# A change to a kernel

A Trainium2 kernel in Tile. Each change is traced through the code before it is run; then its result is given, and at the end why.

## The inputs

From the reference program:

~~~python
D_MODEL = 1024
BATCH = 1
SEQ = 1024
DEPTH = 1
ATT_HEADS = 8
ATT_KV_HEADS = 2
ATT_HEAD_DIM = 64
ATT_GROUP = ATT_HEADS // ATT_KV_HEADS
ATT_Q_DIM = ATT_HEADS * ATT_HEAD_DIM
ATT_KV_DIM = ATT_KV_HEADS * ATT_HEAD_DIM
WINDOW = 128
ATT_BLOCK = 128
ROPE_DIM = ATT_HEAD_DIM // 4
ROPE_THETA = 500000.0
GLA_HEADS = 4
GLA_KEY_DIM = D_MODEL // 2
GLA_VAL_DIM = D_MODEL
GLA_DK = GLA_KEY_DIM // GLA_HEADS
GLA_DV = GLA_VAL_DIM // GLA_HEADS
GLA_GATE_RANK = 16
GLA_GATE_NORM = 16.0
GLA_CHUNK = 64
N_EXPERTS = 16
EXPERT_FF = D_MODEL
CAPACITY_FACTOR = 2
PLE_DIM = 256
EPS = 1e-6
IN_SIZES = (ATT_Q_DIM, ATT_KV_DIM, ATT_KV_DIM,
            GLA_KEY_DIM, GLA_KEY_DIM, GLA_VAL_DIM, GLA_VAL_DIM,
            GLA_GATE_RANK, GLA_GATE_RANK, D_MODEL, D_MODEL)
IN_DIM = ATT_Q_DIM + 2 * ATT_KV_DIM + 2 * GLA_KEY_DIM + 2 * GLA_VAL_DIM + 2 * GLA_GATE_RANK + 2 * D_MODEL
kernel_name = "hybrid_swa_gla_ecmoe_block"
_drawn_inputs = setup_inputs
def setup_inputs(seed: int = 0) -> dict:
    key = jax.random.key(seed)
    ks = jax.random.split(key, 32)
    f32 = jnp.float32
    L, D = DEPTH, D_MODEL
    def w(k, shape, fan_in):
        return jax.random.normal(k, shape, f32) * (fan_in ** -0.5)
    def gain(k, shape):
        return 1.0 + 0.1 * jax.random.normal(k, shape, f32)
    x = jax.random.normal(ks[0], (BATCH, SEQ, D), f32)
    p = jax.random.normal(ks[1], (L, BATCH, SEQ, PLE_DIM), f32)
    offsets = jax.random.randint(ks[2], (BATCH, 1), 0, 1024, dtype=jnp.int32)
    positions = jnp.arange(SEQ, dtype=jnp.int32)[None, :] + offsets
    return {
        "x": x,
        "p": p,
        "positions": positions,
        "norm_mix": gain(ks[3], (L, D)),
        "w_in": w(ks[4], (L, D, IN_DIM), D),
        "gla_gate_up_fwd": w(ks[5], (L, GLA_GATE_RANK, GLA_KEY_DIM), GLA_GATE_RANK),
        "gla_gate_bias_fwd": 1.0 + 0.5 * jax.random.normal(ks[6], (L, GLA_KEY_DIM), f32),
        "gla_gate_up_bwd": w(ks[7], (L, GLA_GATE_RANK, GLA_KEY_DIM), GLA_GATE_RANK),
        "gla_gate_bias_bwd": 1.0 + 0.5 * jax.random.normal(ks[8], (L, GLA_KEY_DIM), f32),
        "attn_sink": 0.5 * jax.random.normal(ks[9], (L, ATT_HEADS), f32),
        "gla_norm": gain(ks[10], (L, GLA_VAL_DIM)),
        "w_branch_attn": w(ks[11], (L, ATT_Q_DIM, D), ATT_Q_DIM),
        "w_branch_gla": w(ks[12], (L, GLA_VAL_DIM, D), GLA_VAL_DIM),
        "w_out": w(ks[13], (L, D, D), D),
        "norm_ffn": gain(ks[14], (L, D)),
        "w_router": w(ks[15], (L, D, N_EXPERTS), D),
        "w_exp_gate": w(ks[16], (L, N_EXPERTS, D, EXPERT_FF), D),
        "w_exp_up": w(ks[17], (L, N_EXPERTS, D, EXPERT_FF), D),
        "w_exp_down": w(ks[18], (L, N_EXPERTS, EXPERT_FF, D), EXPERT_FF),
        "norm_ple": gain(ks[19], (L, D)),
        "w_ple_gate": w(ks[20], (L, D, D), D),
        "w_ple": w(ks[21], (L, PLE_DIM, D), PLE_DIM),
        "norm_final": gain(ks[22], (D,)),
    }
def setup_inputs(seed=0):
    import zlib
    import numpy as np
    out = dict(_drawn_inputs(seed))
    spreads = {}
    factors = {'attn_sink': 8.0, 'norm_ple': 3.221}
    for name, (base, spread) in spreads.items():
        noise = np.random.default_rng([zlib.crc32(name.encode()), seed]).standard_normal(out[name].shape)
        drawn = base * np.exp(spread * noise) if base else spread * noise
        out[name] = __import__('jax').numpy.asarray(drawn.astype(out[name].dtype))
    for name, factor in factors.items():
        out[name] = (out[name] * factor).astype(out[name].dtype)
    return out
~~~

## The kernel

This version passes the check below. Parts that the changes do not touch are left out, as marked.

~~~python
import math
from contextlib import ExitStack, contextmanager
from functools import partial
import concourse.bass as bass
import concourse.tile as tile
from concourse import mybir
from concourse._compat import with_exitstack
F32 = mybir.dt.float32
F32R = mybir.dt.float32r
BF16 = mybir.dt.bfloat16
I32 = mybir.dt.int32
U8 = mybir.dt.uint8
# ... lines 13 to 16 left out
X = mybir.AxisListType.X
T = 1024
NT = 8
D = 1024
KC = 8
# ... lines 22 to 26 left out
SIZE = {F32: 4, F32R: 4, I32: 4, BF16: 2, U8: 1}
class Lines:
    def __init__(self, pool, behind=0):
        self.pool, self.behind = pool, behind
    def tile(self, shape, dt, behind=0, **kw):
        n = math.prod(shape[1:])
        if self.behind:
            at = behind // SIZE[dt]
            t = self.pool.tile([shape[0], n + self.behind // SIZE[dt]], dt, **kw)[:, at:at + n]
            return self.shaped(t, shape)
        per = 128 // SIZE[dt]
        if n % per == 0:
            return self.pool.tile(shape, dt, **kw)
        return self.shaped(self.pool.tile([shape[0], -(-n // per) * per], dt, **kw)[:, 0:n], shape)
# ... lines 41 to 46 left out
def lines(pool, behind=0):
    with pool as p:
        yield Lines(p, behind)
# ... lines 50 to 56 left out
):
# ... lines 58 to 64 left out
    def pool(name, bufs=1, side=None, space=None, behind=0):
        kw = {}
        if side:
            kw["side"] = side
        if space is not None:
            kw["space"] = space
        if space != DRAM:
            kw["reuse_waits"] = "tile"
        made = tc.tile_pool(name=name, bufs=bufs, **kw)
        return made if space is not None or name == "small" else lines(made, behind)
    ctx.enter_context(tc.tile_pool(name="edge", bufs=1, side="right")).tile([128, 24], F32, name="edge")
    const = ctx.enter_context(pool("const"))
    small = ctx.enter_context(pool("small", bufs=3))
    ctx.enter_context(tc.tile_pool(name="edge_small", bufs=1)).tile([128, EDGE_SMALL], F32, name="edge_small")
# ... lines 79 to 81 left out
    BUFS = {"mm": 2, "tr": 2, "a": 2, "b": 2}
    def bank(tag="mm"):
        return ps.tile([128, 512], F32, tag=tag, name="ps_" + tag, bufs=BUFS[tag])
    def bcast_row(ap1d, n):
        return bass.AP(tensor=ap1d.tensor, offset=ap1d.offset, ap=[[0, 128], [1, n]])
    in_order, behind = [False], [None]
    def on_pe(ins):
        if in_order[0]:
            if behind[0] is not None:
                tc.add_manual_dep(ins.ins, behind[0].name,
                                  mybir.DependencyInfo(mybir.DependencyClass.NoSync, mybir.DependencyReason.DATA),
                                  reason="program order")
            behind[0] = ins.ins
        return ins
    def matmul(*args, **kw):
        return on_pe(nc.tensor.matmul(*args, **kw))
    def turn(*args):
        return on_pe(nc.tensor.transpose(*args))
    def split(hi, lo, src, eng=nc.vector):
        return nc.scalar.copy(hi, src), eng.tensor_sub(lo, src, hi)
# ... lines 102 to 105 left out
    def rstd_of(ssum, n, n_col=1, sp=None, eng=nc.vector):
        sp = sp or small
        shape = [128, n_col]
        v = sp.tile(shape, F32, name=f"rs_v{n_col}")
        eng.tensor_scalar(v, ssum, 1.0 / n, EPS, op0=ALU.mult, op1=ALU.add)
# ... lines 111 to 113 left out
        eng.tensor_scalar(y.bitcast(I32), t.bitcast(I32), -1.0, float(0x5F3759DF), op0=ALU.mult, op1=ALU.add)
        for c in (-3.0, -12.0, None):
# ... lines 116 to 120 left out
            if c is not None:
                eng.scalar_tensor_tensor(y, t, c, y, op0=ALU.add, op1=ALU.mult)
            else:
                eng.tensor_scalar(t, t, -0.5 / 4096, 1.5 / 16, op0=ALU.mult, op1=ALU.add)
                eng.tensor_mul(y, y, t)
        return y
    ident = const.tile([128, 128], F32, name="ident")
    nc.gpsimd.memset(ident, 1.0)
    nc.gpsimd.affine_select(ident, ident, pattern=[[1, 128]], compare_op=ALU.is_equal,
# ... lines 130 to 135 left out
    aT_h = aT_pool.tile([128, KC, T], F32R, name="aT_h")
    aT_l = aT_pool.tile([128, KC, T], F32R, name="aT_l")
    sinkb = const.tile([128, 8], F32, name="sinkb")
    cols = const.tile([128, 40], F32, name="cols")
    gnorm, nfcol, plcol, posc = cols[:, 0:8], cols[:, 16:24], cols[:, 24:32], cols[:, 32:40]
# ... lines 141 to 143 left out
    def small_constants(tmpc, after, behind):
# ... lines 145 to 149 left out
        nc.scalar.dma_start(sinkb, bcast_row(sink, 8))
# ... lines 151 to 153 left out
        pt = bank("a")
        turn(pt[:, 0:32], gst, ident[0:32, 0:32])
        turn(pt[:, 32:40], posf, ident[0:8, 0:8])
        nc.vector.tensor_copy(cols, pt[:, 0:40])
# ... lines 158 to 160 left out
        with tc.issue_after(behind):
            nc.vector.tensor_copy(identb, ident)
            nc.vector.tensor_scalar(bmask, jp, 0.0, None, op0=ALU.is_lt)
            nc.vector.tensor_scalar(tri, jp, 0.0, None, op0=ALU.is_ge)
            nc.vector.tensor_scalar(nsink, sinkb, -1.0, None, op0=ALU.mult)
    cosT = const.tile([128, 8, 8], F32, name="cosT")
    sinT = const.tile([128, 8, 8], F32, name="sinT")
    iot = const.tile([128, 128], BF16, name="iot")
    nc.gpsimd.iota(iot, pattern=[[1, 128]], base=1, channel_multiplier=0, allow_small_or_imprecise_dtypes=True)
    tok = const.tile([128, NT, 2], BF16, name="tok")
    nc.gpsimd.iota(tok[:, :, 0], pattern=[[128, NT]], base=0, channel_multiplier=0, allow_small_or_imprecise_dtypes=True)
    nc.gpsimd.iota(tok[:, :, 1], pattern=[[0, NT]], base=0, channel_multiplier=1, allow_small_or_imprecise_dtypes=True)
    posT = const.tile([128, NT, NE], BF16, name="posT")
    TOK = 192
    whl = ctx.enter_context(pool("whl", bufs=4, behind=256))
    def piece(loads, kc=KC, n=256, hl=None, cuts=1, eng=nc.vector, behind=0):
        raw = wraw.tile([128, kc, n], F32, tag="raw", name="raw")
        h, l = [(hl or whl).tile([128, kc, n], F32R, tag=x if hl else "hi", name=x, behind=behind)
                for x in ("wh", "wl")]
        for i in range(cuts):
            ks = slice(i * kc // cuts, (i + 1) * kc // cuts)
            for c0, ap in loads:
                nc.sync.dma_start(raw[:, ks, c0:c0 + ap.shape[1]], ap.rearrange("(c p) n -> p c n", p=128)[:, ks])
        for i in range(cuts):
            ks = slice(i * kc // cuts, (i + 1) * kc // cuts)
            split(h[:, ks], l[:, ks], raw[:, ks], eng[i] if type(eng) is tuple else eng)
        return h, l
    def proj_tok(ps_ap, w, t, c0, n):
        tt = slice(t * 128, (t + 1) * 128)
# ... lines 190 to 201 stand in the diff
    sg_d = dram.tile([2, D, T], F32, name="sg_d")
    m1_d = dram.tile([D, T], F32, name="m1_d")
    oT_d = dram.tile([D, T], F32, name="oT_d")
    b_d = dram.tile([4, 4, 128, 512], F32, name="b_d")
# ... lines 206 to 219 stand in the diff
                    nc.gpsimd.dma_start(sg_d[g, r0:r0 + 128, half * 512:half * 512 + 512], s1)
            if type(sg) is not list:
                nc.gpsimd.dma_start(sg_d[g, r0:r0 + 128].rearrange("p (h t) -> p h t", h=2), sg)
    sB = ExitStack()
    qtp = sB.enter_context(pool("qtp", bufs=NT))
    atA = sB.enter_context(pool("atA", bufs=2))
    gp = sB.enter_context(pool("gp"))
    new_sg = lambda: gp.tile([128, 2, 512], F32, tag="sgr", name="sgr", bufs=2)
    kT_h = atA.tile([128, 2, T], F32R, name="kT_h", bufs=1)
    kT_l = atA.tile([128, T], F32R, name="kT_l", bufs=1)
    va = atA.tile([128, NT, 128], F32, name="va", bufs=1)
    identb = atA.tile([128, 128], BF16, name="identb", bufs=1)
    amask = atA.tile([128, 2, 128], BF16, name="amask", bufs=1)
    nc.gpsimd.memset(amask, 0.0)
    nc.gpsimd.affine_select(amask[:, 0], amask[:, 0], pattern=[[1, 128]], compare_op=ALU.is_ge,
                            fill=-1e30, base=0, channel_multiplier=-1)
    nc.gpsimd.affine_select(amask[:, 1], amask[:, 1], pattern=[[-1, 128]], compare_op=ALU.is_ge,
                            fill=-1e30, base=0, channel_multiplier=1)
    nsink = atA.tile([128, 8], F32, name="nsink", bufs=1)
    def rope(dst, t, nh, pre):
        v = dst.rearrange("p (h d) -> p h d", d=64)
        t1, t2 = v[:, :, 0:8], v[:, :, 8:16]
        cs = cosT[:, t].unsqueeze(1).to_broadcast([128, nh, 8])
        sn = sinT[:, t].unsqueeze(1).to_broadcast([128, nh, 8])
        tm = [atA.tile([128, nh, 8], F32, name=f"{pre}{i}", bufs=1) for i in range(4)]
        nc.vector.tensor_tensor(tm[0], t1, cs, op=ALU.mult)
        nc.vector.tensor_tensor(tm[1], t2, sn, op=ALU.mult)
        nc.vector.tensor_tensor(tm[2], t2, cs, op=ALU.mult)
# ... lines 248 to 250 left out
    def kv_tile(t):
        pq = bank("mm")
        proj_tok(pq[:, 0:256], w_kv, t, 0, 256)
        nc.vector.tensor_copy(va[:, t], pq[:, 128:256])
        kt = atA.tile([128, 128], F32, name="kt", bufs=1)
        nc.scalar.copy(kt, pq[:, 0:128])
        rope(kt, t, 2, "rk")
        return kt
    def k_turned(t, kt):
        pt = bank("a")
        tt = slice(t * 128, (t + 1) * 128)
        turn(pt[:, 0:128], kt, ident)
        for g in range(2):
            r, o = [slice(i * 64, i * 64 + 64) for i in (g, 1 - g)]
            nc.scalar.copy(kT_h[r, g, tt], pt[r, 0:128])
            nc.gpsimd.tensor_copy(kT_h[o, g, tt], kT_h[r, g, tt])
            nc.vector.tensor_sub(kT_l[r, tt], pt[r, 0:128], kT_h[r, g, tt])
    qts, qT, w_q = [], {}, []
    def q_proj(t):
        qt = qtp.tile([128, 512], F32, name="qt")
        pq = bank("b")
        for g in range(2):
            proj_tok(pq[:, g * 256:(g + 1) * 256], w_q[g], t, 0, 256)
        nc.scalar.copy(qt.rearrange("p (c g d) -> p g c d", g=2, d=64),
                       pq.rearrange("p (g c d) -> p g c d", g=2, d=64))
        rope(qt, t, 8, "rq")
        qts.append(qt)
    with pool("wqp", behind=256) as wqp, pool("pro", bufs=2) as pro, pool("pro1") as pro1:
# ... lines 279 to 281 left out
        def load_x(t):
            xt = pro.tile([128, D], F32, name="xt", bufs=4)
            nc.sync.dma_start(xt, x[t * 128:(t + 1) * 128])
            xts.append(xt)
        load_x(0)
        nc.sync.dma_start(nmix, bcast_row(norm_mix, D))
        w_kv = piece([(0, w_in[:, C_KA:C_KA + 256])], cuts=2, eng=(nc.vector, nc.gpsimd), behind=TOK)
        load_x(1)
        w_q.append(piece([(0, w_in[:, 0:256])], cuts=2, behind=TOK))
        load_x(2)
        w_q.append(piece([(0, w_in[:, 256:512])], hl=wqp, cuts=2, behind=64))
        load_x(3)
        rs = {}
        def norm_tile(t):
            if t + 4 < NT:
                load_x(t + 4)
            if t in (0, 1, 2, 4, 6):
                grp = range(t, t + (2 if t > 1 else 1))
                for u in grp:
                    junk = pro.tile([128, D], F32, name="a")
                    nc.scalar.activation(junk, xts[u], AF.Square, accum_out=ss[:, u:u + 1])
# ... lines 303 to 308 left out
            else:
                for cs, eng in ((slice(0, 512), nc.vector), (slice(512, D), nc.gpsimd)):
                    eng.tensor_mul(a[:, cs], xts[t][:, cs], nmix[:, cs])
                diag = pro1.tile([128, 128], F32, name="diag")
                made = nc.vector.tensor_scalar(diag, ident, rs[t], None, op0=ALU.mult)
            for g in range(2):
                pt = bank("tr")
                for c in range(4):
                    o, i = slice(c * 128, (c + 1) * 128), slice((g * 4 + c) * 128, (g * 4 + c + 1) * 128)
                    if t:
                        turn(pt[:, o], a[:, i], ident)
# ... lines 320 to 322 left out
                turned = split(aT_h[sl], aT_l[sl], pt.rearrange("p (c t) -> p c t", c=4))[1]
# ... lines 324 to 327 left out
        def rotary():
# ... lines 329 to 336 left out
            nc.vector.tensor_scalar(nrd, ang, 1.0 / (2 * math.pi), MAGIC, op0=ALU.mult, op1=ALU.add)
            nc.vector.tensor_scalar(nrd, nrd, -MAGIC, None, op0=ALU.add)
            for c in (C1, C2, C3):
                nc.vector.scalar_tensor_tensor(ang, nrd, -c, ang, op0=ALU.mult, op1=ALU.add)
            nc.vector.tensor_scalar(ang, ang, 3.1415925, -3.1415925, op0=ALU.min, op1=ALU.max)
            nc.scalar.activation(sinT, ang, AF.Sin)
            nc.scalar.activation(cosT, ang, AF.Sin, scale=0.5)
            nc.vector.tensor_mul(cosT, cosT, cosT)
            nc.vector.tensor_scalar(cosT, cosT, -2.0, 1.0, op0=ALU.mult, op1=ALU.add)
# ... lines 346 to 360 left out
    def z_proj():
        with pool("zw") as zw:
            wz = zw.tile([128, KC, 32], F32, name="wz")
            nc.scalar.dma_start(wz, w_in[:, C_Z:C_Z + 32].rearrange("(c p) n -> p c n", p=128))
            wzp = zw.tile([128, KC, 64], F32R, name="wzp")
            split(wzp[:, :, 0:32], wzp[:, :, 32:64], wz)
            nc.gpsimd.memset(zT[96:128].bitcast(F32), 1.0)
            for half in range(2):
                hs = slice(half * 512, half * 512 + 512)
                pz = bank()
                for k in range(KC):
                    if k:
                        matmul(pz[0:32], wzp[:, k, 0:32], aT_l[:, k, hs], start=False, stop=False)
                    matmul(pz[0:64], wzp[:, k], aT_h[:, k, hs], start=k == 0, stop=k == KC - 1)
                    if k == 0:
                        matmul(pz[0:32], wzp[:, k, 0:32], aT_l[:, k, hs], start=False, stop=False)
                z2 = zw.tile([32, 512], F32, name="z2", bufs=2)
                nc.scalar.copy(z2, pz[32:64])
                z = zw.tile([32, 512], F32, name="z", bufs=2)
                nc.vector.tensor_add(z, z2, pz[0:32])
                nc.scalar.copy(zT[0:32, hs], z)
                nc.gpsimd.tensor_copy(zT[32:64, hs], zT[0:32, hs])
                nc.vector.tensor_sub(zT[64:96, hs], z, zT[0:32, hs])
            U0 = zw.tile([128, 2, 512], F32, name="U0")
            nc.gpsimd.memset(U0, 0.0)
            for d, (up, bias) in enumerate(((up_f, bias_f), (up_b, bias_b))):
                for b in range(3):
                    nc.scalar.dma_start(U0[b * 32 + d * 16:b * 32 + d * 16 + 16, d], up)
                for b in range(2):
                    nc.scalar.dma_start(U0[96 + b:97 + b, d], bias.unsqueeze(0))
            nc.scalar.copy(U, U0)
# ... lines 392 to 398 left out
            nc.vector.tensor_scalar(him, lowm, -1.0, 1.0, op0=ALU.mult, op1=ALU.add)
            nc.vector.tensor_copy(U[32:64], ul[32:64])
            nc.vector.tensor_scalar(ul[96:128], ul[96:128], lowm[96:128], None, op0=ALU.mult)
            nc.vector.scalar_tensor_tensor(U[96:128], U[96:128].bitcast(F32), him[96:128], ul[96:128],
                                           op0=ALU.mult, op1=ALU.add)
    gate_proj(0, 0, new_sg)
    z_proj()
    with pool("lp") as lp:
        one = lp.tile([128, 128], F32, name="one")
        nc.gpsimd.memset(one, 1.0)
        for h in range(4):
            if h:
                gate_proj(0, h, new_sg)
            lt = lp.tile([128, 4, 512], F32, name="lt", bufs=2)
            lm = lp.tile([128, 4, 512], F32, name="lm", bufs=2)
            for u in (3, 2, 1, 0):
                pp = bank("a")
# ... lines 416 to 420 left out
            nc.scalar.activation(lt, lt, AF.Exp, scale=-1.0)
            nc.scalar.activation(lt, lt, AF.Ln, bias=1.0)
            mid = small.tile([128, 4, 2, 2], F32, name="mid")
            for u in (3, 2, 1, 0):
                nc.vector.tensor_sub(lt[:, u], lm[:, u], lt[:, u])
                for c in range(4):
                    ls = slice(c * 128, c * 128 + 128)
                    a, b = lm[:, u, ls], lt[:, u, ls]
                    if c >= 2:
                        a, b = a[:, ::-1], b[:, ::-1]
                    nc.vector.tensor_tensor_scan(a, one, b, 0.0, op0=ALU.mult, op1=ALU.add)
                bc = lm[:, u].rearrange("p (c l) -> p c l", l=128)
                md = mid[:, u].rearrange("p d c -> p (d c)")
                nc.vector.tensor_copy(md, bc[:, :, 63])
                nc.gpsimd.tensor_tensor(bc, bc, md.unsqueeze(2).to_broadcast([128, 4, 128]), op=ALU.subtract)
                nc.gpsimd.dma_start(b_d[h, u], lm[:, u])
            nc.scalar.activation(em[:, h].rearrange("p d (u c) -> p d u c", c=2),
                                 mid.rearrange("p u d c -> p d u c"), AF.Exp, scale=1.0 / 16)
    sU.close()
    ap2 = sB.enter_context(pool("at2", bufs=2))
    def q_tile(t):
        pt = bank("tr")
        for c in range(4):
            turn(pt[:, c * 128:(c + 1) * 128], qts[t][:, c * 128:(c + 1) * 128], ident)
        qhl = ap2.tile([128, 2, 4, 128], F32R, name="qT")
        pt = pt.rearrange("p (c t) -> p c t", c=4)
        for g in range(2):
            r, o = [slice(i * 64, i * 64 + 64) for i in (g, 1 - g)]
            nc.scalar.copy(qhl[r, g], pt[r])
# ... lines 450 to 490 stand in the diff
            rd = small.tile([128, 2, 2], F32, name="rd")
            nc.vector.tensor_add(rd, den, es)
            nc.vector.reciprocal(rd, rd)
            for g in range(2):
# ... lines 495 to 553 stand in the diff
    g2 = sC.enter_context(pool("g2"))
    gnh = g2.tile([128, 8], F32, name="gnh")
    nc.vector.tensor_scalar(gnh, gnorm, 0.5, None, op0=ALU.mult)
    def gla_head(h):
        hc = slice(h * 128, (h + 1) * 128)
        w_v = piece([(0, w_in[:, C_VG + h * 256:C_VG + (h + 1) * 256])], behind=TOK)
        v_h = g2.tile([128, NT, 256], F32R, name="v_h")
        v_l = g1.tile([128, NT, 256], F32R, name="v_l")
        for u in range(4):
            pv = bank().rearrange("p (a n) -> p a n", a=2)
            for a in range(2):
                proj_tok(pv[:, a], w_v, 2 * (3 - u) + a, 0, 256)
            tt = slice(2 * (3 - u), 2 * (3 - u) + 2)
            split(v_h[:, tt], v_l[:, tt], pv)
        w_qk = piece([(0, w_in[:, C_QG + h * 128:C_QG + (h + 1) * 128]),
                      (128, w_in[:, C_KG + h * 128:C_KG + (h + 1) * 128])])
        egm = g2.tile([128, 2, 8], F32, name="egm", bufs=2)
        Q = {}
        def half_qk(half):
            qr = g1.tile([128, 512], F32, name="qr")
            kr = g1.tile([128, 512], F32, name="kr")
            pq = bank()
            proj_T(pq, w_qk, half, 0)
            nc.scalar.mul(qr, pq, 128.0 ** -0.5)
            pk = bank()
            proj_T(pk, w_qk, half, 128)
            nc.scalar.copy(kr, pk)
            return qr, kr
        def quarter(u, qr, kr):
# ... lines 583 to 588 left out
            nc.scalar.activation(ep, bd, AF.Exp, scale=1.0 / 16)
            nc.scalar.activation(en, bd, AF.Exp, scale=-1.0 / 16)
            cs = slice(2 * u, 2 * u + 2)
            epc = ep.rearrange("p d (c l) -> p d c l", l=128)
            nc.vector.tensor_copy(egm[:, 0, cs], epc[:, 0, :, 127])
            nc.vector.tensor_copy(egm[:, 1, cs], epc[:, 1, :, 0])
# ... lines 595 to 598 left out
            split(qf[0], qf[1], ep[:, 0])
            split(qb[0], qb[1], ep[:, 1])
            pt = bank("tr")
            for i in range(4):
                turn(pt[:, i * 128:(i + 1) * 128],
                                    en.rearrange("p d l -> p (d l)")[:, i * 128:(i + 1) * 128], ident)
# ... lines 605 to 607 left out
            split(ktk[0], ktk[1], pt4)
# ... lines 609 to 611 left out
        def state(prev, f, kv):
# ... lines 613 to 615 left out
            else:
                nc.vector.scalar_tensor_tensor(w, prev[0], prev[1], kv, op0=ALU.mult, op1=ALU.add)
# ... lines 618 to 631 left out
        def intra(u):
            ensure(u)
            _, _, ep, en, _ = Q[u]
            pa = bank("a").rearrange("p (d c l) -> p d c l", d=2, c=2)
# ... lines 636 to 640 left out
            nc.scalar.copy(am, pa[:, 0])
# ... lines 642 to 645 left out
            split(amh, aml, am)
            AM[u] = amh, aml
        intra(3)
        for u in (3, 2, 1, 0):
            qf, qb, _, _, ktk = Q[u]
            amh, aml = AM[u]
            po = bank("b").rearrange("p (a n) -> p a n", a=2)
            for j in (1, 0):
# ... lines 654 to 656 left out
                pk = bank("a").rearrange("p (d n) -> p d n", d=2)
                if n > 0:
                    mm3(pk[:, 1], ktk[0][:, 1, j], ktk[1][:, 1, j], v_h[:, n], v_l[:, n], True, True)
                    ensure((n - 1) // 2)
                    f = small.tile([128, 1], F32, name="fb")
                    nc.vector.tensor_mul(f, egm[:, 1, n:n + 1], em[:, h, 1, n - 1:n])
                    st, sp = state(st, f, pk[:, 1])
                if n < 7:
                    mm3(pk[:, 0], ktk[0][:, 0, j], ktk[1][:, 0, j], v_h[:, n], v_l[:, n], True, True)
                    nc.scalar.copy(kvf[:, n], pk[:, 0])
                if j == 0 and u:
                    intra(u - 1)
                mm3(po[:, j], amh[:, j], aml[:, j], v_h[:, n], v_l[:, n], True, old is None)
                if old is not None:
                    mm3(po[:, j], qb[0][:, ls], qb[1][:, ls], old[0], old[1], False, True)
            nc.scalar.copy(oa[:, 2 * u:2 * u + 2], po)
        w_r = piece([(0, w_in[:, C_RG + h * 256:C_RG + (h + 1) * 256])])
        w_g = gate_piece(1, 3) if h == 3 else None
        st, sp = None, None
        for n in range(1, 8):
            f = small.tile([128, 1], F32, name="ff")
            nc.vector.tensor_mul(f, egm[:, 0, n - 1:n], em[:, h, 0, n:n + 1])
            st, sp = state(st, f, kvf[:, n - 1])
            po = bank("b")
            qf = Q[n // 2][0]
            ls = slice((n % 2) * 128, (n % 2) * 128 + 128)
            mm3(po[:, 0:256], qf[0][:, ls], qf[1][:, ls], sp[0], sp[1], True, True)
            nc.vector.tensor_add(oa[:, n], po[:, 0:256], oa[:, n])
        rT = g2.tile([128, 2, T], F32, name="rT")
        for c in range(2):
            for half in range(2):
                pr = bank()
                proj_T(pr, w_r, half, c * 128)
                th = g2.tile([128, 512], F32, name="th")
                nc.scalar.activation(th, pr, AF.Tanh, scale=0.5)
                nc.vector.scalar_tensor_tensor(rT[:, c, half * 512:half * 512 + 512], th, 1.0, pr,
                                               op0=ALU.add, op1=ALU.mult)
        dst = rT if h < 3 else wraw.tile([128, 2, T], F32, tag="raw", name="raw")
        ss = small.tile([128, NT], F32, name="ss8")
        for n in range(NT):
            jk = g2.tile([128, 256], F32, tag="am", name="jk")
            nc.scalar.activation(jk, oa[:, n], AF.Square, accum_out=ss[:, n:n + 1])
# ... lines 699 to 701 left out
        for c in range(2):
            for half in range(2):
                pt = bank("tr")
                for i in range(4):
                    turn(pt[:, i * 128:(i + 1) * 128],
                                        oa[:, half * 4 + i, c * 128:(c + 1) * 128], ident)
                hs = slice(half * 512, half * 512 + 512)
                nc.vector.scalar_tensor_tensor(dst[:, c, hs], pt, gnh[:, 2 * h + c:2 * h + c + 1], rT[:, c, hs],
# ... lines 710 to 723 left out
    def parts(raw, shape, pools, eng=nc.vector):
        hi, lo = [slot(p, shape, F32R) for p in pools]
        nc.scalar.copy(hi, raw)
# ... lines 727 to 737 left out
    def mpiece(w, k0, c0, rawp, pools, eng=nc.vector, gain=None, queue=nc.sync):
        raw = loaded(rawp, (4, 512), w[k0 * 128:(k0 + 4) * 128, c0:c0 + 512], queue)
# ... lines 740 to 748 left out
    def bg_load(q, p):
        return loaded(p, (KC, 256), w_bg[:, q * 256:(q + 1) * 256])
    bg = [parts(bg_load(0, rawX), (KC, 256), LL)]
    oT = []
    for h, rp in enumerate((rawX, wraw, rawX)):
        oT.append(parts(loaded(rp, (2, T), oT_d[h * 256:(h + 1) * 256]), (2, T), AA if h < 2 else (rawB, rawB)))
    after_oT = last_load[0]
    oT.append(parts(oT_last, (2, T), (rawE, rawE)))
    with pool("sgp", bufs=2, side="right") as sgp:
        gate_proj(1, 3, lambda: [sgp.tile([128, 512], F32, name="sgh") for _ in range(2)], w_g)
# ... lines 759 to 762 left out
    mT = [slot(rawC, (KC, 256)) for _ in range(4)]
    for q in range(4):
        if q + 1 < 4:
            bg.append(parts(bg_load(q + 1, wraw if q == 0 else rawX), (KC, 256), LL))
        wh, wl = bg[q]
        rows = slice(q * 256, q * 256 + 256)
        sg2, m12, pms = [], [], {}
        for half in range(2):
            hs = slice(half * 512, half * 512 + 512)
            sg = mg.tile([128, 2, 512], F32, name="sg2")
            m1 = mg.tile([128, 2, 512], F32, name="m1r")
            with tc.issue_after(after_oT):
                nc.sync.dma_start(sg, sg_d[1, rows, hs].rearrange("(c p) t -> p c t", p=128))
                nc.sync.dma_start(m1, m1_d[rows, hs].rearrange("(c p) t -> p c t", p=128))
            sg2.append(sg)
            m12.append(m1)
        groups = [(half, c) for half in range(2) for c in range(2)]
        if q == 0:
            order = [(k, g) for k in range(KC) for g in groups]
        else:
            order = [(k, (half, c)) for half in range(2) for k in range(KC) for c in range(2)]
        for k, (half, c) in order:
            if k == 0:
                pms[half, c] = bank("b" if half else "mm")
            hs = slice(half * 512, half * 512 + 512)
            cs = slice(c * 128, c * 128 + 128)
            mm3(pms[half, c], wh[:, k, cs], wl[:, k, cs], oT[k // 2][0][:, k % 2, hs], oT[k // 2][1][:, k % 2, hs],
                k == 0, k == KC - 1)
            if k == KC - 1:
                sg = sg2[half][:, c]
                nc.vector.scalar_tensor_tensor(sg, sg, 1.0, pms[half, c], op0=ALU.add, op1=ALU.mult)
                for i in range(2):
                    ts = slice(i * 256, i * 256 + 256)
                    nc.vector.tensor_add(mT[2 * half + i][:, 2 * q + c], sg[:, ts], m12[half][:, c, ts])
# ... lines 797 to 810 left out
    wr = o1.tile([128, KC, 32], F32, name="wr")
# ... lines 812 to 814 left out
    for k in range(KC):
# ... lines 816 to 820 left out
    top, b1, b2, part, other = [o1.tile([128, 128], F32, name=x) for x in ("top", "b1", "b2", "part", "other")]
    for z in (*[cand[t] for t in (0, 4, 6, 7)], other):
        nc.gpsimd.memset(z, 0.0)
    def largest(src, dst, n):
        for r in range(n // 8):
            m8 = dst[:, 8 * r:8 * r + 8]
            nc.vector.max(m8, src)
            if r < n // 8 - 1:
                nc.vector.match_replace(out=src, in_to_replace=m8, in_values=src, imm_value=-1.0)
# ... lines 830 to 847 left out
    def beside(src, n, pairs):
        for a, b in pairs:
            nc.vector.tensor_copy(other[a * 32:a * 32 + 16, 0:n], src[b * 32:b * 32 + 16, 0:n])
    def sorted_tiles(t):
# ... lines 852 to 859 left out
        return joined(b1[0:80, 0:2 * n], part[0:80, 0:n], other[0:80, 0:n], b2[0:80, 0:2 * n])
# ... lines 861 to 863 left out
    def four_tiles():
        s = sorted_tiles(0)
        beside(s, 128, ((0, 1), (2, 3)))
        s = merged(s[0:80], other[0:80], slice(0, 80), b2)
        beside(s, 128, ((0, 2),))
        merged(s[0:NE], other[0:NE], slice(0, NE), top)
    def two_tiles():
        s = sorted_tiles(4)
        beside(s, 128, ((0, 2),))
        s = merged(s[0:NE], other[0:NE], slice(0, NE), b2)
        merged(top[0:NE], s, slice(0, NE), top)
    def one_tile(t):
        s = sorted_tiles(t)
        beside(s, 64, ((0, 2),))
        return joined(cand[0][0:NE], s[0:NE, 0:64], other[0:NE, 0:64], top2[0:NE])
    top2 = o1.tile([128, 128], F32, name="top2")
    def msplit(t):
        hl = slot(rawB, (2, KC, 128), F32R)
        split(hl[:, 0], hl[:, 1], mT[t // 2][:, :, t % 2 * 128:t % 2 * 128 + 128])
# ... lines 883 to 886 left out
    def p_turned(raw, pT):
        for g in range(2):
            pt = bank("tr")
            for c in range(4):
                turn(pt[:, c * 128:(c + 1) * 128],
                                    raw[:, 2 * g + c // 2, c % 2 * 128:c % 2 * 128 + 128], ident)
            sl = slice(2 * g, 2 * g + 2)
            split(pT[:, 0, sl], pT[:, 1, sl], pt.rearrange("p (t c k) -> p t c k", t=2, c=2))
    def p_product(pw, pT, wp, i, halves=range(2)):
        for c in halves:
            cc = slice(c * 512, c * 512 + 512)
            po = bank("b")
            for k in range(2):
                mm3(po, pT[:, 0, i, k], pT[:, 1, i, k], wp[0][:, k, cc], wp[1][:, k, cc], k == 0, k == 1)
            nc.scalar.mul(pw[:, i % 2, cc], po, 0.5)
    hts, rss, logits, hl = {}, {}, {}, {0: msplit(0)}
    def w_half(t, c, between):
# ... lines 904 to 911 left out
        po = bank("mm")
        for k in range(KC):
            if k in between:
                between[k]()
            w = wo[k // 4, c]
            mm3(po, mh[:, k], ml[:, k], w[0][:, k % 4], w[1][:, k % 4], k == 0, k == KC - 1)
        cc = slice(c * 512, c * 512 + 512)
        nc.vector.scalar_tensor_tensor(ht[:, cc], po, 0.5, ht[:, cc], op0=ALU.mult, op1=ALU.add)
        if c == 1:
            nc.gpsimd.dma_start(h_d[tt], ht)
            ss = small.tile([128, 1], F32, name="ss")
            junk = o2.tile([128, D], BF16, name="junk", bufs=1)
            nc.scalar.activation(junk, ht, AF.Square, accum_out=ss)
            rss[t] = rstd_of(ss, D)
    hTs = {}
    def h_turned(t):
        hT = hTs[t] = o2.tile([128, KC, 128], F32, name="hT", bufs=1)
        for g in range(2):
            pt = bank("tr")
            for c in range(4):
                turn(pt[:, c * 128:(c + 1) * 128],
                                    hts[t][:, (g * 4 + c) * 128:(g * 4 + c + 1) * 128], ident)
            nc.scalar.copy(hT[:, g * 4:g * 4 + 4], pt.rearrange("p (c t) -> p c t", c=4))
    def router(t):
        hT = hTs[t]
        pl = bank("a")
        for k in range(KC):
# ... lines 939 to 941 left out
        nc.scalar.copy(lg4, pl[:, 0:128])
    def affinities(t):
        rs = rss[t]
        pa = bank("a")
        turn(pa[:, 0:128], logits[t], ident)
        lg = small.tile([128, NE], F32, name="lg")
        nc.vector.tensor_reduce(lg, pa[:, 0:128].rearrange("p (g e) -> p e g", g=4)[:, 0:NE], axis=X, op=ALU.add)
        nmx = small.tile([128, 1], F32, name="nmx1")
        nc.vector.tensor_reduce(nmx, lg, axis=X, op=ALU.max, negate=True)
        nc.vector.tensor_mul(nmx, nmx, rs)
        aff = affA[:, t]
        den = small.tile([128, 1], F32, name="den1")
        nc.scalar.activation(aff, lg, AF.Exp, bias=nmx, scale=rs, accum_out=den)
        rd = small.tile([128, 1], F32, name="rd1")
        nc.vector.reciprocal(rd, den)
        nc.vector.tensor_scalar(aff, aff, rd, None, op0=ALU.mult)
    def aff_turned(t):
        nonlocal placed
        aff, rs = affA[:, t], rss[t]
        pa = bank("a")
        turn(pa[0:NE, 0:128], aff, ident)
        n = 128 // cut[t]
        for q in range(cut[t]):
# ... lines 965 to 967 left out
            else:
                placed = nc.scalar.copy(to, by).ins
# ... lines 970 to 981 left out
    in_order[0] = True
    for t in range(NT):
        was = [{}, {}]
        if t:
            was = [{3: partial(h_turned, t - 1), 6: partial(router, t - 1)},
                   {1: partial(affinities, t - 1), (3 if t > 5 else 7): partial(aff_turned, t - 1)}]
# ... lines 988 to 992 left out
        if t == 5:
            pT = slot(rawC, (2, 4, 2, 128), F32R)
            p_turned(p_raw, pT)
    def p_half(n):
# ... lines 997 to 1000 left out
        p_product(pw, pT, wp, i, (c,))
# ... lines 1002 to 1015 left out
    nc.vector.tensor_reduce(cg[:, 0:1], gtl[:, 0], axis=X, op=ALU.min)
    nc.vector.tensor_scalar(gtl[:, 1], gtl[:, 0], cg[:, 0:1], None, op0=ALU.is_gt)
    nc.vector.tensor_reduce(cg[:, 1:2], gtl[:, 1], axis=X, op=ALU.add)
    pt = bank("a")
    for i in range(2):
        turn(pt[:, i * NE:(i + 1) * NE], cg[:, i:i + 1].to_broadcast([NE, 128]), ident[0:NE, 0:NE])
# ... lines 1022 to 1027 left out
    pr = bank("a")
# ... lines 1029 to 1039 left out
    nc.vector.tensor_tensor(sl1, pr[:, 1], thr[:, 1:2].to_broadcast([128, NT, NE]), op=ALU.add)
    nc.vector.tensor_tensor(sl1, sl1, msk[:, 1], op=ALU.mult)
    nc.vector.tensor_tensor(posT, sl0, sl1, op=ALU.add)
    st = {}
    idxs = eg.tile([128, NE], I32, name="idxs", bufs=1)
    def tokens(e):
# ... lines 1046 to 1048 left out
        pi = bank("a")
# ... lines 1050 to 1052 left out
        ins = nc.vector.tensor_scalar(idx, pi[:, 0:1], pi[:, 1:2], None, op0=ALU.add).ins
        st[e] = dict(idx=idx)
        return ins
    def gather(e):
        xg = st[e]["xg"] = eg.tile([128, TW], F32, name="xg", bufs=1)
        return nc.gpsimd.indirect_dma_start(
            out=xg, out_offset=None, in_=xn_d[:, :],
            in_offset=bass.IndirectOffsetOnAxis(ap=st[e]["idx"][:, 0:1], axis=0)).ins
# ... lines 1061 to 1071 left out
    def turned(src, th, tl, g, tag):
        pt = bank(tag)
        for c in range(4):
            turn(pt[:, c * 128:(c + 1) * 128],
                                      src[:, (g * 4 + c) * 128:(g * 4 + c + 1) * 128], ident)
        return split(th[:, g * 4:g * 4 + 4], tl[:, g * 4:g * 4 + 4], pt.rearrange("p (c t) -> p c t", c=4))
    def quarter_of(po, src, w, q):
# ... lines 1079 to 1081 left out
        hi, lo = [slot(rawE if n % 3 == 2 else whl, (2, D), F32R) for _ in range(2)]
        with ExitStack() as es:
# ... lines 1084 to 1086 left out
            lo_ins[0] = split(hi, lo, raw)[1].ins
# ... lines 1088 to 1095 left out
    def hl_pair(po, name, **kw):
        return [po.tile([128, KC, 128], F32R, name=name + x, **kw) for x in ("_h", "_l")]
# ... lines 1098 to 1101 left out
    def begin(e):
        st[e]["xt"] = hl_pair(e2, "xt")
        col = st[e]["col"] = eg.tile([128, NE + 1], F32, name="col", bufs=NE)
        for g in range(2):
            here, _ = turned(st[e]["xg"], *st[e]["xt"], g, "a")
        with tc.issue_after(here.ins):
            nc.scalar.copy(col, st[e]["xg"][:, D:TW])
    def gate(e, after):
        s = st[e]
        s["hid"] = e2.tile([128, D], F32, name="hid")
        pg = two_banks()
# ... lines 1113 to 1146 left out
    def tokens_of(e, after=None):
# ... lines 1148 to 1150 left out
    def ahead(e):
        if e < NE:
            begin(e)
        if e + 1 < NE:
            gather(e + 1)
# ... lines 1156 to 1167 left out
    in_order[0] = False
# ... lines 1169 to 1174 left out
    pT = next_slot((2, 4, 2, 128), F32R)
# ... lines 1176 to 1185 left out
    def rows(src, t, n=2):
# ... lines 1187 to 1204 left out
        pt = bank("tr")
# ... lines 1206 to 1216 left out
        nc.scalar.activation(junk, ht, AF.Square, accum_out=ss)
# ... lines 1218 to 1221 left out
    def ple(t):
# ... lines 1223 to 1228 left out
        for i, (c0, n) in enumerate(groups):
            po = bank("mm")
            for k in range(KC):
                w = wg[k // 4, c0 // 512]
                ws = slice(c0 % 512, c0 % 512 + n)
                mm3(po[:, 0:n], nT[0][:, k], nT[1][:, k], w[0][:, k % 4, ws], w[1][:, k % 4, ws], k == 0, k == KC - 1)
            cc = slice(c0, c0 + n)
            sg = f2.tile([128, 512], F32, name="sg3")[:, 0:n]
# ... lines 1237 to 1240 left out
        sm = small.tile([128, 1], F32, name="ssm")
# ... lines 1242 to 1258 left out
def kernel(**inputs):
# ... lines 1260 to 1265 left out
    arrays, args = {}, []
    for name in _INS:
        a = _np.ascontiguousarray(inputs[name])
        arrays[f"in_{name}_dram"] = a
        args.append(nc.dram_tensor(f"in_{name}_dram", a.shape, _mybir.dt.from_np(a.dtype), kind="ExternalInput").ap())
    for i, (shape, dtype) in enumerate(_OUTS):
        dt = _mybir.dt.from_np(_np.dtype(dtype))
        args.append(nc.dram_tensor(f"out_{i}_dram", shape, dt, kind="ExternalOutput").ap())
# ... lines 1274 to 1278 left out
~~~

## The check

Each version is built for the chip and then run in the instruction-level simulator with its race detector on. The run must end, and the outputs must be finite and agree with the reference within bounds. A version can fail by a data race, a semaphore race, a deadlock, NaN or inf, wrong values, a read of memory that it has not written, or a refusal by the build. The simulator fills memory that was never written with NaN and refuses most reads of bytes that still belong to an earlier tile. Tile gives a tile its slot at its first write; tiles of one tag take their slots in the order in which the code first writes them, while other ready work may be reordered; a deadlock over slots is found when the kernel is built.

## Change 1, to the kernel above

~~~diff
--- before.py
+++ after.py
@@ -190,12 +190,16 @@
         for k in range(KC):
             mm3(ps_ap, aT_h[:, k, tt], aT_l[:, k, tt], w[0][:, k, c0:c0 + n], w[1][:, k, c0:c0 + n],
                 k == 0, k == KC - 1)
-    def proj_T(ps_ap, w, half, c0, src=None, nk=KC):
+    def proj_T(*args, **kw):
+        for _ in steps_T(*args, **kw):
+            pass
+    def steps_T(ps_ap, w, half, c0, src=None, nk=KC):
         sh, sl = src or (aT_h, aT_l)
         tt = slice(half * 512, half * 512 + 512)
         for k in range(nk):
             mm3(ps_ap, w[0][:, k, c0:c0 + 128], w[1][:, k, c0:c0 + 128], sh[:, k, tt], sl[:, k, tt],
                 k == 0, k == nk - 1)
+            yield
     sZ = ExitStack()
     zp = sZ.enter_context(pool("zp"))
     em = zp.tile([128, 4, 2, 8], F32, name="em")
@@ -206,14 +210,19 @@
     def gate_piece(g, q):
         base = (C_GA, C_GG)[g]
         return piece([(0, w_in[:, base + q * 256: base + (q + 1) * 256])])
-    def gate_proj(g, q, new, w=None, cols=range(2)):
+    def gate_proj(*args, **kw):
+        for _ in gate_steps(*args, **kw):
+            pass
+    def gate_steps(g, q, new, w=None, ahead=None):
         w = w or gate_piece(g, q)
-        for c in cols:
+        for c in range(2):
+            if c and ahead:
+                ahead()
             r0 = (q * 2 + c) * 128
             sg = new()
             for half in range(2):
                 pg = bank("mm")
-                proj_T(pg, w, half, c * 128)
+                yield from steps_T(pg, w, half, c * 128)
                 s1 = sg[half] if type(sg) is list else sg[:, half]
                 nc.scalar.activation(s1, pg, AF.Tanh, scale=0.5)
                 if type(sg) is list:
@@ -450,41 +459,41 @@
             nc.vector.tensor_sub(qhl[o, g], pt[r], qhl[r, g])
         qT[t] = qhl
     atT = {}
-    def attn_block(b):
+    S = {}
+    def around(b):
         lo_b, hi_b = max(0, b - 1), min(NT - 1, b + 1)
-        nk = hi_b - lo_b + 1
-        if b % 4 == 0:
-            atT[b // 4] = (ap2.tile([128, 4, 512], F32R, name="atT_h", bufs=1),
-                           ap2.tile([128, 4, 512], F32R, name="atT_l", bufs=1))
-        ah, al = atT[b // 4]
-        qhl = qT[b]
-        ks = slice(lo_b * 128, (hi_b + 1) * 128)
+        return lo_b, hi_b - lo_b + 1
+    sinks = [v.rearrange("p (g c) -> p g c", g=2) for v in (sinkb, nsink)]
+    def scores(i, c):
+        b, cp = i // 2, i % 2
+        lo_b, nk = around(b)
+        qhl, hc = qT[b], 2 * cp + c
+        ks = slice(lo_b * 128, (lo_b + nk) * 128)
         n = nk * 128
-        sinks = [v.rearrange("p (g c) -> p g c", g=2) for v in (sinkb, nsink)]
-        for cp in range(2):
+        if c == 0:
+            S[i] = ([[None] * 2 for _ in range(2)], small.tile([128, 2, 2], F32, name="nmx"),
+                    small.tile([128, 2, 2], F32, name="den"))
+        sm, nmx, den = S[i]
+        pss = [bank("a") for _ in range(2)]
+        for g in range(2):
+            matmul(pss[g][:, 0:n], qhl[:, g, hc], kT_h[:, g, ks], start=True, stop=False)
+        for g in range(2):
+            r = slice(g * 64, g * 64 + 64)
+            matmul(pss[g][:, 0:n], qhl[r, g, hc], kT_l[r, ks], start=False, stop=False)
+        for g in range(2):
+            if b > 0:
+                matmul(pss[g][:, 0:128], identb, amask[:, 0], start=False, stop=b == NT - 1)
+            if b < NT - 1:
+                matmul(pss[g][:, n - 128:n], identb, amask[:, 1], start=False, stop=True)
+        for g in range(2):
+            sm[g][c] = ap2.tile([128, 384], F32, name="sm", bufs=8)
+            nm = nmx[:, g, c:c + 1]
+            nc.vector.tensor_reduce(nm, pss[g][:, 0:n], axis=X, op=ALU.max, negate=True)
+            nc.vector.tensor_scalar(nm, nm, 0.125, sinks[1][:, g, hc:hc + 1], op0=ALU.mult, op1=ALU.min)
+            nc.scalar.activation(sm[g][c][:, 0:n], pss[g][:, 0:n], AF.Exp, bias=nm, scale=0.125,
+                                 accum_out=den[:, g, c:c + 1])
+        if c == 1:
             cs = slice(2 * cp, 2 * cp + 2)
-            sm = [[ap2.tile([128, 384], F32, name="sm", bufs=6) for _ in range(2)] for _ in range(2)]
-            nmx = small.tile([128, 2, 2], F32, name="nmx")
-            den = small.tile([128, 2, 2], F32, name="den")
-            for c in range(2):
-                hc = 2 * cp + c
-                pss = [bank("a") for _ in range(2)]
-                for g in range(2):
-                    matmul(pss[g][:, 0:n], qhl[:, g, hc], kT_h[:, g, ks], start=True, stop=False)
-                for g in range(2):
-                    r = slice(g * 64, g * 64 + 64)
-                    matmul(pss[g][:, 0:n], qhl[r, g, hc], kT_l[r, ks], start=False, stop=False)
-                for g in range(2):
-                    if b > 0:
-                        matmul(pss[g][:, 0:128], identb, amask[:, 0], start=False, stop=b == NT - 1)
-                    if b < NT - 1:
-                        matmul(pss[g][:, n - 128:n], identb, amask[:, 1], start=False, stop=True)
-                for g in range(2):
-                    nm = nmx[:, g, c:c + 1]
-                    nc.vector.tensor_reduce(nm, pss[g][:, 0:n], axis=X, op=ALU.max, negate=True)
-                    nc.vector.tensor_scalar(nm, nm, 0.125, sinks[1][:, g, hc:hc + 1], op0=ALU.mult, op1=ALU.min)
-                    nc.scalar.activation(sm[g][c][:, 0:n], pss[g][:, 0:n], AF.Exp, bias=nm, scale=0.125,
-                                         accum_out=den[:, g, c:c + 1])
             es = small.tile([128, 2, 2], F32, name="es")
             nc.vector.tensor_add(es, sinks[0][:, :, cs], nmx)
             nc.scalar.activation(es, es, AF.Exp)
@@ -495,59 +504,128 @@
                 for c in range(2):
                     nc.vector.tensor_scalar(sm[g][c][:, 0:n], sm[g][c][:, 0:n], rd[:, g, c:c + 1],
                                             None, op0=ALU.mult)
-            po = bank("b")[:, 0:256]
-            for j in range(nk):
-                pt = bank("tr")
-                for g in range(2):
-                    for c in range(2):
-                        o = (g * 2 + c) * 128
-                        turn(pt[:, o:o + 128], sm[g][c][:, j * 128:(j + 1) * 128], ident)
-                pT = ap2.tile([128, 512], F32, name="PT", bufs=3)
-                nc.scalar.copy(pT, pt)
-                for g in range(2):
-                    r = slice(g * 64, g * 64 + 64)
-                    matmul(po[r], va[:, lo_b + j, r], pT[:, g * 256:g * 256 + 256],
-                                     start=j == 0, stop=j == nk - 1)
-            qs = slice((b % 4) * 128, (b % 4) * 128 + 128)
-            split(ah[:, cs, qs], al[:, cs, qs], po.rearrange("p (c t) -> p c t", c=2))
-    n_m1 = [0]
-    def m1_half(half, q):
+    def weighted(i, between):
+        b, cp = i // 2, i % 2
+        lo_b, nk = around(b)
+        sm = S.pop(i)[0]
+        po = bank("b")[:, 0:256]
+        pTs = {}
+        def sm_turned(j):
+            pt = bank("tr")
+            for g in range(2):
+                for c in range(2):
+                    o = (g * 2 + c) * 128
+                    turn(pt[:, o:o + 128], sm[g][c][:, j * 128:(j + 1) * 128], ident)
+            pTs[j] = ap2.tile([128, 512], F32, name="PT", bufs=3)
+            nc.scalar.copy(pTs[j], pt)
+        sm_turned(0)
+        sm_turned(1)
+        for j in range(nk):
+            between(j)
+            for g in range(2):
+                r = slice(g * 64, g * 64 + 64)
+                matmul(po[r], va[:, lo_b + j, r], pTs[j][:, g * 256:g * 256 + 256], start=j == 0, stop=j == nk - 1)
+            if j + 2 < nk:
+                sm_turned(j + 2)
+        cs = slice(2 * cp, 2 * cp + 2)
+        if b // 4 in atT:
+            at_split(b, cs, po.rearrange("p (c t) -> p c t", c=2))
+        else:
+            if cp == 0:
+                kept[b] = qtp.tile([128, 512], F32, name="qt")
+            nc.scalar.copy(kept[b][:, cp * 256:cp * 256 + 256], po)
+    kept = {}
+    def at_split(b, cs, src):
+        ah, al = atT[b // 4]
+        qs = slice((b % 4) * 128, (b % 4) * 128 + 128)
+        split(ah[:, cs, qs], al[:, cs, qs], src)
+    def at_half(half):
+        atT[half] = (ap2.tile([128, 4, 512], F32R, name="atT_h", bufs=1),
+                     ap2.tile([128, 4, 512], F32R, name="atT_l", bufs=1))
+        for b, v in kept.items():
+            at_split(b, slice(0, 4), v.rearrange("p (c t) -> p c t", c=4))
+    def m1_piece(q):
         wba_v = w_ba.rearrange("(g c d) n -> g d c n", g=2, d=64)
-        hs = slice(half * 512, half * 512 + 512)
         raw = wraw.tile([128, 4, 512], F32, tag="raw", name="raw")
         for g in range(2):
             nc.sync.dma_start(raw[g * 64:(g + 1) * 64], wba_v[g][:, :, q * 512:(q + 1) * 512])
         wh, wl = [whl.tile([128, 4, 512], F32R, tag="hi", name=x) for x in ("wh", "wl")]
         split(wh, wl, raw)
-        for c2 in range(2):
-            n_m1[0] += 1
-            if n_m1[0] % 3:
+        return wh, wl
+    m1_sg, m1_at = [], [0]
+    def m1_gate():
+        n = m1_at[0]
+        if n < 8:
+            half, r0 = n // 4, n % 4 * 256
+            hs = slice(half * 512, half * 512 + 512)
+            if n % 3:
                 sg = gp.tile([128, 2, 512], F32, tag="sgr", name="sgr", bufs=2)
             else:
                 sg = ap2.tile([128, 2, 512], F32, name="sgm", bufs=1)
+            nc.sync.dma_start(sg, sg_d[0, r0:r0 + 256, hs].rearrange("(c p) t -> p c t", p=128))
+            m1_sg.append(sg)
+            m1_at[0] += 1
+    def m1_steps(half, q, w, ahead=None):
+        hs = slice(half * 512, half * 512 + 512)
+        for c2 in range(2):
+            if c2 and ahead:
+                ahead()
+            if m1_at[0] != 4:
+                m1_gate()
+            sg = m1_sg.pop(0)
             rows = slice(q * 512 + c2 * 256, q * 512 + c2 * 256 + 256)
-            nc.sync.dma_start(sg, sg_d[0, rows, hs].rearrange("(c p) t -> p c t", p=128))
             for c in range(2):
                 pm = bank("mm")
-                proj_T(pm, (wh, wl), 0, (c2 * 2 + c) * 128, src=atT[half], nk=4)
+                yield from steps_T(pm, w, 0, (c2 * 2 + c) * 128, src=atT[half], nk=4)
                 nc.vector.scalar_tensor_tensor(sg[:, c], sg[:, c], 1.0, pm, op0=ALU.add, op1=ALU.mult)
             nc.gpsimd.dma_start(m1_d[rows, hs].rearrange("(c p) t -> p c t", p=128), sg)
-    def half_gate(b):
-        if b % 2:
-            half_w[0] = gate_piece(1, b // 2)
-        gate_proj(1, b // 2 if b % 2 else b // 2 - 1, new_sg, half_w[0], (1 - b % 2,))
-    half_w = [None]
+    jobs = [("g", 0), ("g", 1), ("m", 0, 0), ("m", 0, 1), ("g", 2), ("m", 1, 0), ("m", 1, 1)]
+    ws = {}
+    def prepare(n):
+        if n < len(jobs):
+            kind, *at = jobs[n]
+            ws[n] = gate_piece(1, at[0]) if kind == "g" else m1_piece(at[1])
+            if n in (2, 5):
+                m1_gate()
+    def all_steps():
+        for n, (kind, *at) in enumerate(jobs):
+            ahead = partial(prepare, n + 1)
+            yield from gate_steps(1, at[0], new_sg, ws[n], ahead) if kind == "g" else m1_steps(*at, ws[n], ahead)
+    others = all_steps()
+    n_other, first_m1, second = [0], 64, 96
+    def other(n, upto=160):
+        for _ in range(n):
+            if n_other[0] < (upto if 0 in done else first_m1):
+                next(others, None)
+                n_other[0] += 1
+                if n_other[0] == second:
+                    at_half(1)
+    done = set()
+    prepare(0)
+    at_half(0)
+    in_order[0] = True
     q_tile(0)
-    for b in range(NT):
-        if b + 1 < NT:
-            q_tile(b + 1)
-        attn_block(b)
-        if 0 < b < 7:
-            half_gate(b)
-        if b > 5:
-            m1_half(0, b - 6)
-    m1_half(1, 0)
-    m1_half(1, 1)
+    other(1)
+    scores(0, 0)
+    other(3)
+    scores(0, 1)
+    other(2)
+    units = 2 * NT
+    for i in range(units):
+        if i + 1 < units:
+            scores(i + 1, 0)
+            other(4)
+            scores(i + 1, 1)
+        def between(j):
+            other(1, 125)
+            if j == 1 and i % 2 == 0 and i + 2 < units:
+                q_tile(i // 2 + 1)
+        weighted(i, between)
+        if i == NT - 1:
+            done.add(0)
+        other(1, 125)
+    other(160)
+    in_order[0], behind[0] = False, None
     sB.close()
     sC = ExitStack()
     g1 = sC.enter_context(pool("g1"))
~~~

### Trace

1. Hunks in diff order.
- `proj_T` becomes a drain of the generator `steps_T`, one yield per k (PSUM tag "mm").
- `gate_proj` becomes a drain of `gate_steps`. `cols` is dropped, `ahead` is added, and it touches tags "mm", "sgr" and DRAM `sg_d`.
- `attn_block` splits into `scores(i, c)` (tag "a" banks, "sm" with bufs 6 to 8, small "nmx", "den", "es", "rd") and `weighted(i, between)` (tags "b", "tr", "PT", and new "qt" tiles `kept[b]`).
- `at_half` and `at_split` write `atT_h` and `atT_l`, bufs=1.
- `m1_half` becomes `m1_piece`, `m1_gate` and `m1_steps` (tags "raw", "hi", "sgr", "sgm", DRAM `m1_d`).
- `jobs`, `prepare` and `other` form a driver that interleaves steps. `in_order[0] = True` covers the phase.

2. Callers of `gate_proj`. `gate_proj(0, h, new_sg)` and `gate_proj(1, 3, lambda: ..., w_g)` put their arguments into g, q, new, w. No remaining printed caller passes `cols`. Closed.

3. Do the constants match the step counts? A gate job yields 2 c × 2 halves × 8 k = 32. An m job yields 2 c2 × 2 c × 4 k = 16. The running totals are g0 32, g1 64, m00 80, m01 96, g2 128, m10 144, m11 160. So `first_m1` 64, `second` 96 and 160 all fit.

4. Do the `m1_gate` loads pair with their pops? `prepare(2)` loads n=0.
- Job 2 loads n=1 and pops 0, then loads 2 and pops 1.
- Job 3 loads 3 and pops 2, then `m1_at[0] != 4` is false and it pops 3.
- `prepare(5)` loads 4. Job 5 loads 5 and pops 4, then loads 6 and pops 5. Job 6 loads 7 and pops 6, then pops 7.

The rows `n % 4 * 256` equal `q * 512 + c2 * 256`. "sgm" holds n = 0, 3, 6, and each predecessor's store is issued before the next load. For "sgr" in job 4 the order is c=0 tile, load 4, c=1 tile; the c=0 store is issued before the third tile. Closed.

5. "hi" slots (whl bufs=4). A piece takes two, and `prepare(n + 1)` runs halfway through job n, so at most four are live. Job n-1 has issued all its matmuls by then. Closed.

6. With PE in program order, could a bank wait on a later PE instruction? "a": two banks are filled and read inside one `scores` call. "tr": filled and copied inside `sm_turned` or `q_tile`. "b": one `po` is open per `weighted`. "mm": stays open across yields, but only `others` uses it. Every earlier bank's last matmul precedes the new bank's first. The Trainium skill's PSUM page ("PSUM — Partial Sum Buffer") warns that accumulation groups sharing a bank clear each other's bits; these interleaved groups sit in different banks, and `po[r]` for the two g uses different quadrants. Closed.

7. "sm" slots: `scores(i+1, 0)` and `scores(i+1, 1)` add four tiles beside unit i's four, which is 8 of 8. `weighted(i)` then finishes its four before unit i+2. "nmx" and "den" end inside `scores(i, 1)`. The growth is 2 × 1536 = 3072 bytes; the total over all pools cannot be formed from the printed lines.

8. "qT" has bufs=2. `q_tile(i // 2 + 1)` runs at j == 1 of even i: i=0 gives tile 1, used by `scores(2, 0)` in trip 1; i=12 gives tile 7. j == 1 always exists, since nk is 2 or 3. The evicted `qT[b-1]` has had its last scores. "PT" has bufs=3 and at most two are live before `sm_turned(j + 2)`, which follows the matmul of j. Closed.

9. Are atT tiles of half 0 complete before the m steps read them? Until `done` holds 0, `other` stops at 64. `done.add(0)` follows `weighted(7)`, the cp=1 unit of block 3. Step 65 is the first m step. Closed. Replacing them at `second` = 96 is after the last half-0 matmul, so the bufs=1 slot can be released.

10. When exactly does `at_half(1)` fire, and what does `kept` hold then? n_other starts at 1+3+2 = 6. Each trip but the last adds 4 + nk + 1 where no cap binds.
- i=0: 13. i=1: 20 (b=0, nk=2).
- i=2..6 (nk=3, +8 each): 28, 36, 44, 52, 60.
- i=7: 60+4 = 64, the three `between` calls are capped, then `done.add(0)` and one step: 65.
- i=8: 73. i=9: 81. i=10: 89.
- i=11: `other(4)` gives 93; `between(0)` 94, `between(1)` 95, `between(2)` 96.

The cap of 125 does not bind. At 96, `if n_other[0] == second: at_half(1)` runs, inside `weighted(11)`.

11. Unit 11 is b = 5, cp = 1. Its own copy into `kept[5]` stands after the j loop, so it has not been issued. The writers of `kept` so far:
- `weighted(8)` and `weighted(9)` wrote `kept[4]` columns 0:256 and 256:512.
- `weighted(10)`, cp = 0, did `kept[b] = qtp.tile(...)` and copied `po` into `kept[5][:, 0:256]` only.

`at_half(1)` then loops over `kept.items()` and calls `at_split(b, slice(0, 4), v.rearrange("p (c t) -> p c t", c=4))`. For b = 5 this makes `split` read all four c groups, columns 0:512. Columns 256:512 of that tile have no writer.

12. Could anything write those columns first, or could the read be narrower? After `at_half(1)`, `b // 4 in atT` is true, so unit 11 takes the `at_split(b, cs, ...)` branch and never writes `kept[5]`. The slice `slice(0, 4)` is fixed. Closed against the change.

13. What do the bytes hold? "qt" has bufs NT = 8, and `qtp` has already served `qts[0..7]`. The ninth and tenth tiles of the tag, `kept[4]` and `kept[5]`, reuse slots of q tiles already turned. Columns 256:512 of `kept[5]` therefore still belong to an earlier qt tile, so the simulator refuses the read. The later `at_split` of unit 11 overwrites atT columns `cs` = 2:4 with the right product, so final values would have been repaired, but the illegal read comes first.

14. Remaining place: after the phase, `in_order[0], behind[0] = False, None` leaves nothing dangling, and `other(160)` drains the rest up to 160.

15. Weighing. Slots, banks, step counts and load pairing hold. The one fault is fixed by Python-time counts and so is the same on every schedule: step 96 falls within the second unit of block 5, where `kept[5]` is only half written. The forecast is a refused read of another tile's bytes in the `split` of `at_half(1)`.

Verdict before the run: it reads memory that it has not written, or goes out of bounds (chance of passing: 5 in 100).

### Result

The version read memory that it had not written, or went out of bounds.

~~~text
RuntimeError: Attempt to read data for sbuf tensor qt_3382 (id: 368) accessed memory that's potentially conflicting with
  - qt_477 (line 39, id: 84)
~~~

## Trying a fix

Steps 10 to 13 found it: `qt_3382` is the half-written `kept[5]`, `qt_477` (line 39, id 84) the q tile whose bytes lie under its unwritten columns. The repair must split only halves already copied, leaving the timing of `at_half(1)` alone.

~~~diff
--- before.py
+++ after.py
@@ -532,7 +532,6 @@
             at_split(b, cs, po.rearrange("p (c t) -> p c t", c=2))
         else:
-            if cp == 0:
-                kept[b] = qtp.tile([128, 512], F32, name="qt")
-            nc.scalar.copy(kept[b][:, cp * 256:cp * 256 + 256], po)
+            kept[i] = kept[i - 1] if cp else qtp.tile([128, 512], F32, name="qt")
+            nc.scalar.copy(kept[i][:, cp * 256:cp * 256 + 256], po)
     kept = {}
     def at_split(b, cs, src):
@@ -543,6 +542,8 @@
         atT[half] = (ap2.tile([128, 4, 512], F32R, name="atT_h", bufs=1),
                      ap2.tile([128, 4, 512], F32R, name="atT_l", bufs=1))
-        for b, v in kept.items():
-            at_split(b, slice(0, 4), v.rearrange("p (c t) -> p c t", c=4))
+        for i, v in kept.items():
+            cp = i % 2
+            at_split(i // 2, slice(2 * cp, 2 * cp + 2),
+                     v[:, cp * 256:cp * 256 + 256].rearrange("p (c t) -> p c t", c=2))
     def m1_piece(q):
         wba_v = w_ba.rearrange("(g c d) n -> g d c n", g=2, d=64)
~~~

At step 96 `kept` holds units 8, 9 and 10, so only three written halves are read; unit 11 then splits `po` directly. The count reaches 123 after unit 15, below 128, so every block of half 1 is split before job 5 reads it. No tile or byte is added. One extra pair of split instructions is emitted, and the phase after the old stop is still unproven in the simulator, so a second fault could be hidden there. Chance of passing: 88 in 100.

The patched version produced NaN or inf.

~~~text
NonfiniteError: m1_d_109 has 131072 nan elements, 100%
~~~

### A second try, on top of the first

The refused read is gone, and a second fault that it hid now shows. The message gives 131072 NaN elements of `m1_d_109`, which is 256 rows by 512 columns: one `m1_d` block. A call of `next` runs `steps_T` only up to its `yield`, which follows the matmuls. The jobs yield 160 times, and `other(160)` stops once `n_other[0]` is 160. The generator then hangs at the last `yield`, so the final `scalar_tensor_tensor` and the `dma_start` into `m1_d` for half 1, q = 1, c2 = 1 are never issued. The later load into `m1` reads that unwritten block. Step 14 took the drain for complete. The end must run `others` to exhaustion; `proj_T` and `gate_proj` already do so with their loops.

~~~diff
--- before.py
+++ after.py
@@ -626,5 +626,6 @@
             done.add(0)
         other(1, 125)
-    other(160)
+    for _ in others:
+        pass
     in_order[0], behind[0] = False, None
     sB.close()
~~~

The loop issues the 37 steps left after 123 and then the tail past step 160, so all eight 256 by 512 blocks of `m1_d` are stored before `sB.close()`. `at_half(1)` has already fired at 96, so bypassing the counter loses nothing, and `prepare(7)` does nothing. The tail adds no tile. What remains is a value or race fault in phases after this one, which change 1 does not edit. Chance of passing: 92 in 100.

The patched version passed the check.

The run confirms that both NaN and the refused read are gone and that the simulator's check passes; the patched version was not run on a chip. The patch cures both faults: unwritten columns are no longer read, and the last store is issued. It keeps the interleaving and `at_half(1)` at step 96, and emits one more pair of split instructions. The first hunks were tested without the drain loop, whereas the drain was tested only together with them.

## Why change 1 failed

The check decides the read: most reads of bytes still owned by an earlier tile are refused, this one in `split` among them. Before the change each unit split its own `po` straight after its last matmul, so no flush could meet half a block.

By the code a chip would not be harmed by this read (not run): unit 11 rewrites groups 2:4 of block 5 before job 5.

Second rule: code after a generator's last `yield` needs one more `next`; `m1_half` ran straight through.

The trace in hindsight. Steps 10 to 13 decided the first fault.

Step 14 is false: "leaves nothing dangling, and `other(160)` drains the rest". The gating of `sg[:, 1]` and the final `m1_d` store need a 161st call.

Step 3 is false for the same reason where it says "64, `second` 96 and 160 all fit": 64 and 96 fit because later calls resume the generator, 160 does not.

Step 15's "The one fault" is false: there are two. Its claim that the step counts hold is false in the same way as step 3. On a chip too, the later load would read DRAM that this kernel had not written (not run). The pass of the patched version bears out the slot and bank order of steps 5 to 8 at the build and in the simulator only, not on a chip.

To carry over. When straight code becomes a step-counted generator, check which half-finished tiles exist at the step that triggers a flush, and whether the last counted `next` also runs the code after the final yield.
